# A change to a kernel

A Trainium2 kernel in raw Bass for eight cores. Each change is traced through the code before it is run; then its result is given, and at the end why.

## The inputs

From the reference program:

~~~python
D_MODEL = 2048
BATCH = 8
SEQ = 2048
DEPTH = 1
CHUNK = 64
SUB_CHUNK = 16
N_SUB = CHUNK // SUB_CHUNK
A_HEADS = 8
A_HEAD_DIM = 128
A_WIDTH = A_HEADS * A_HEAD_DIM
B_HEADS = 4
B_KEY_DIM = 128
B_VAL_DIM = 256
B_KEY_WIDTH = B_HEADS * B_KEY_DIM
B_VAL_WIDTH = B_HEADS * B_VAL_DIM
GK_RANK = 16
GATE_LOGIT_NORMALIZER = 16.0
IN_WIDTH = 4 * A_WIDTH + 2 * B_KEY_WIDTH + 2 * B_VAL_WIDTH + GK_RANK + 2 * D_MODEL
FFN_HIDDEN = -(-(8 * D_MODEL) // (3 * 256)) * 256
N_MOD = 6
EPS = 1e-6
kernel_name = "hgrn2_gla_parallel_hybrid_adaln"
def setup_inputs(seed: int = 0) -> dict:
    key = jax.random.key(seed)
    ks = jax.random.split(key, 20)
    D, L = D_MODEL, DEPTH
    def nrm(k, shape, s):
        return jax.random.normal(k, shape, jnp.float32) * s
    return {
        "x": nrm(ks[0], (BATCH, SEQ, D), 1.0),
        "c": nrm(ks[1], (BATCH, D), 1.0),
        "w_ada": nrm(ks[2], (L, D, N_MOD * D), 0.5 * D ** -0.5),
        "b_ada": nrm(ks[3], (L, N_MOD * D), 0.01),
        "norm1_w": 1.0 + nrm(ks[4], (L, D), 0.02),
        "w_in": nrm(ks[5], (L, D, IN_WIDTH), D ** -0.5),
        "w_gk2": nrm(ks[6], (L, GK_RANK, B_KEY_WIDTH), GK_RANK ** -0.5),
        "b_gk2": nrm(ks[7], (L, B_KEY_WIDTH), 0.01),
        "lb_param": nrm(ks[8], (L + 1, A_WIDTH), 0.5),
        "a_norm_w": 1.0 + nrm(ks[9], (L, A_HEAD_DIM), 0.02),
        "b_norm_w": 1.0 + nrm(ks[10], (L, B_VAL_DIM), 0.02),
        "w_up_a": nrm(ks[11], (L, A_WIDTH, D), A_WIDTH ** -0.5),
        "w_up_b": nrm(ks[12], (L, B_VAL_WIDTH, D), B_VAL_WIDTH ** -0.5),
        "w_o": nrm(ks[13], (L, D, D), D ** -0.5),
        "norm2_w": 1.0 + nrm(ks[14], (L, D), 0.02),
        "w_ffn_in": nrm(ks[15], (L, D, 2 * FFN_HIDDEN), D ** -0.5),
        "w_ffn_out": nrm(ks[16], (L, FFN_HIDDEN, D), FFN_HIDDEN ** -0.5),
        "final_norm_w": 1.0 + nrm(ks[17], (D,), 0.02),
    }
~~~

## The kernel

This version passes the check below. Parts that the changes do not touch are left out, as marked.

~~~python
import numpy as np
import concourse.bass as bass
import concourse.mybir as mybir
from concourse.bass_utils import run_bass_kernel_spmd
from contextlib import ExitStack
F32 = mybir.dt.float32
BF16 = mybir.dt.bfloat16
AF = mybir.ActivationFunctionType
ALU = mybir.AluOpType
D = 2048
T = 2048
ST = 1024
# ... lines 13 to 19 stand in the diff
SM_NF = 128
SM_LB0 = 144
SM_LB1 = 152
# ... lines 23 to 27 left out
HEADS = [('B', 0), ('A', 0), ('A', 1), ('B', 1), ('A', 2), ('A', 3), ('B', 2), ('A', 4), ('A', 5), ('B', 3), ('A', 6), ('A', 7)]
NSTEP = {'A': 8, 'B': 12, 'C': 8}
TAIL = {
# ... lines 31 to 37 stand in the diff
        self.h = h
        self.name = name
        self.n = 0
        self.marks = {}
    def up(self, key=None, by=1):
        self.n += by
        if key is not None:
            self.marks[key] = self.n
        return by
    def at(self, key):
        return self.marks.get(key, 1) if Count.counting else self.marks[key]
# ... lines 49 to 52 left out
        self.at = {}
class NoIns:
    def then_inc(self, sem, by=1):
        return self
class NoEngine:
    def wait_ge(self, sem, value):
        return None
# ... lines 60 to 63 left out
    def activation(self, *a, **k):
        return NoIns()
# ... lines 66 to 69 left out
    def scalar_tensor_tensor(self, *a, **k):
        return NoIns()
# ... lines 72 to 74 left out
        return NoIns()
    def memset(self, *a, **k):
        return NoIns()
# ... lines 78 to 84 stand in the diff
    smalls_d = din("smalls", [128, NSM])
    wgk2_d = din("wgk2", [128, 512])
    cst_d = din("cst", [128, 128 + 512 + 1024 + 512])
    w_ada_d = din("w_ada_l", [96, 128, 2048])
# ... lines 89 to 97 left out
    with es:
        R1b = es.enter_context(nc.sbuf_tensor("R1", [128, 64 * KB // 4], F32))
        R23b = es.enter_context(nc.sbuf_tensor("R23", [128, 94 * KB // 4], F32))
        WRb = es.enter_context(nc.sbuf_tensor("WR", [128, NSLOT * 4 * KB // 4], F32))
        CSb = es.enter_context(nc.sbuf_tensor("CS", [128, 21 * KB // 4], F32))
        PBb = es.enter_context(nc.psum_tensor("PB", [128, 4096], F32))
        def mem(base, off, n, dt, parts=128):
            size = n * (2 if dt == BF16 else 4)
            ap = base[0:parts, off // 4:(off + size) // 4]
# ... lines 107 to 109 left out
        def r23(off, n, dt, parts=128):
            return mem(R23b, off, n, dt, parts)
        def cs(off, n, dt, parts=128):
            return mem(CSb, off, n, dt, parts)
# ... lines 114 to 123 left out
        mod = cs(o, 96, F32); o += 384
        a1 = cs(o, 16, F32); o += 64
        a2 = cs(o, 16, F32); o += 64
# ... lines 127 to 141 left out
        def sm(c0, n=1):
            return smalls[:, c0:c0 + n]
# ... lines 144 to 210 left out
        def bank(b):
            return PBb[:, b * 512:(b + 1) * 512]
# ... lines 213 to 215 left out
        B_T, B_A, B_S, B_O = 4, 5, 6, 7
# ... lines 217 to 220 left out
        full = {b: sem(f"bank_full_{b}") for b in range(4, 8)}
        free = {b: sem(f"bank_read_{b}") for b in range(4, 8)}
        pe_sq = sem("squares_added")
        pe_ada = sem("modulation_part_done")
# ... lines 225 to 231 left out
        dve_mod = sem("modulation_columns_written")
# ... lines 233 to 246 left out
        wsem = [es.enter_context(nc.semaphore(f"weights_landed_{i}")) for i in range(NSLOT)]
# ... lines 248 to 268 left out
        def wait_evicted(e, key):
            u = pd.at[key]
            e.wait_ge(free_pd[pair_of(u)].h, level(u))
        def read_of(key):
            return free_pd[pair_of(pd.at[key])]
        def bank_use(b, key):
            banks[b].n += 1
            banks[b].at[key] = banks[b].n
        def wait_bank_free(e, b):
            if banks[b].n > 1:
                e.wait_ge(free[b].h, banks[b].n - 1)
        def wait_bank_read(e, b, key):
            e.wait_ge(free[b].h, banks[b].at[key])
# ... lines 282 to 289 left out
        def wait_loaded(e, key):
            i = ring.at.get(key, 0)
            e.wait_ge(wsem[i % NSLOT], 16 * (i // NSLOT + 1))
# ... lines 293 to 312 left out
        def pe_seven(e, key, prev, w1, w2, X, read_c, t1):
# ... lines 314 to 319 left out
            def part(name, out, lhs, rhs, first):
# ... lines 321 to 354 left out
        def pe_up(e, name, s, fc, hf, chunks):
# ... lines 356 to 362 left out
            ins.then_inc(full[4 + hf].h, full[4 + hf].up(key))
# ... lines 364 to 367 left out
        def pe_ada_part(e, blk, kq, c, sem_, key):
            wait_loaded(e, ('ada', blk, kq))
            w = slot_ap(('ada', blk, kq), 2048)
            for j in range(4):
                kc = kq * 4 + j
                ins = e.matmul(PBb[32 * j:32 * j + 32, c:c + 512], condw[:, kc * 32:kc * 32 + 32], w[:, j * 512:(j + 1) * 512],
                               start=kq == 0, stop=kq == 3)
            if kq < 3:
                ins.then_inc(pe_ada.h, pe_ada.up(('ada', blk, kq)))
            else:
                ins.then_inc(sem_.h, sem_.up(key))
        def pe_ada_turn(e, blk, out, sem_, key):
            rb = row_of(blk)
            for j in range(4):
                ins = e.matmul(out[:, j:j + 1], rb[:, j * 128:(j + 1) * 128], one_f, start=True, stop=True)
            ins.then_inc(sem_.h, sem_.up(key))
        def row_of(blk):
            return rowbuf[blk % 2 if blk < 8 else 0]
# ... lines 386 to 390 left out
        def pe_turn_pd(e, blk):
            wait_evicted(e, ('ada', blk))
# ... lines 393 to 419 left out
        def pe_transposes(e, src, key):
# ... lines 421 to 424 left out
            ins.then_inc(full[B_T].h, full[B_T].up(key))
        def pe_step(e, s, i, step):
# ... lines 427 to 436 left out
            elif step[0] == 'A':
# ... lines 438 to 449 left out
                ins.then_inc(full[B_A].h, full[B_A].up((step, s, i)))
            elif step[:2] == 'KV':
# ... lines 452 to 454 left out
                wait_bank_free(e, B_S)
                wait_bank_free(e, B_O)
# ... lines 457 to 464 left out
                ins.then_inc(full[B_O].h, full[B_O].up((step, s, i)))
            elif step[0] == 'O':
# ... lines 467 to 484 left out
                ins.then_inc(full[B_A].h, full[B_A].up((step, s, i)))
            elif step[0] == 'N':
# ... lines 487 to 493 left out
                ins.then_inc(full[nb].h, full[nb].up((step, s, i)))
        def kv_place(C, c, ci):
            if C == 64:
                return (B_S, B_O)[c % 2], ci // 2, c // 2, 64 * (c % 2), 64
            return (B_S, B_O)[ci // 2], ci % 2, c, 0, 128
        def pe_heads(e, s):
# ... lines 500 to 510 left out
            for i, (kind, h) in enumerate(HEADS):
                for slot in range(NSTEP[kind]):
# ... lines 513 to 518 left out
                    if s == 0 and (i, slot) in ADA_AT:
                        pe_ada_pd(e, blk)
                    elif s == 0 and (i, slot - 1) in ADA_AT:
                        pe_turn_pd(e, blk)
                        blk += 1
        def pe_merge(e, s):
# ... lines 525 to 537 left out
            back(0)
            back(1)
            for fc in range(2, 16):
# ... lines 541 to 565 stand in the diff
                    pe_half(e, ('o', s, fc, hf), ('o', s, fc), mg, hf,
                            each=(lambda kc: e.wait_ge(dve_mg.h, dve_mg.at(('mg', s, kc)))) if fc == 0 and hf == 0 else None)
                if fc > 0:
# ... lines 569 to 587 left out
        def wait_banks_45(e):
            e.wait_ge(free[B_T].h, banks[B_T].n)
            e.wait_ge(free[B_A].h, banks[B_A].n)
        def wait_banks_67(e):
            e.wait_ge(free[B_S].h, banks[B_S].n)
            e.wait_ge(free[B_O].h, banks[B_O].n)
        def pe_ffn(e, s, before):
# ... lines 595 to 603 left out
            def add_input():
                while todo:
                    c = todo.pop()
                    e.wait_ge(act_sq.h, act_sq.at(('n', c)))
                    pe_squares(e, slot_ap(('x', s + 1, 0, c), 1024), B_S, ('n', c), c == 0, c == 15)
            def ahead():
                for k in pull:
                    if k == 0:
                        wait_banks_67(e)
                    add_input()
                    if k < 16:
                        todo.append(k)
                    return
            for q in range(4):
# ... lines 618 to 624 stand in the diff
                            jj = q * 11 + kc
                            if jj < 3:
                                wait_evicted(e, ('fu', s, jj, hf))
# ... lines 628 to 633 stand in the diff
                            e.wait_ge(act_norm.h, act_norm.at(('rsD', s, 1)))
                        if fc > 0:
                            e.wait_ge(act_sq.h, act_sq.at(('g', s, fc - 1)))
# ... lines 637 to 733 left out
        def act_gk_low(e, s):
# ... lines 735 to 738 left out
            e.activation(out=gkl, in_=PBb[:, c:c + 1024], func=AF.Copy).then_inc(read_of(key).h, read_of(key).up(by=2))
        def act_step(e, s, i, step):
            S = set_of(i)
            dv, ne, C, nch = geom(i)
            if step in ('V0', 'V1', 'T1', 'K'):
                key = ('K', s, i) if step == 'T1' else (step, s, i)
                e.wait_ge(full[B_T].h, full[B_T].at(key))
                dst = S.VT[int(step[1])] if step[0] == 'V' else S.KT
                e.activation(out=dst, in_=pt_bf, func=AF.Copy).then_inc(free[B_T].h, free[B_T].up())
            elif step[0] == 'O':
# ... lines 749 to 756 left out
                e.wait_ge(full[B_A].h, full[B_A].at((step, s, i)))
                e.activation(out=o_sb[ec if ne > 1 else hf], in_=bank(B_A), func=AF.Copy).then_inc(act_tail.h, act_tail.up(('o', s, i, hf, ec)))
                e.activation(out=S.SQ[ec], in_=bank(B_A), func=AF.Square).then_inc(free[B_A].h, free[B_A].up())
            elif step[0] == 'N':
# ... lines 761 to 766 left out
                e.wait_ge(full[nb].h, full[nb].at((step, s, i)))
                e.activation(out=rstd_t, in_=bank(nb), func=AF.Ln, bias=EPS, scale=1.0 / dv).then_inc(free[nb].h, free[nb].up())
                wait_bank_read(e, nb, (step, s, i))
                e.activation(out=rstd_t, in_=rstd_t, func=AF.Exp, scale=-0.5).then_inc(act_tail.h, act_tail.up(('rstd', s, i, hf)))
        def act_heads(e, s):
            blk = 8
            for i, (kind, h) in enumerate(HEADS):
                for slot in range(NSTEP[kind]):
# ... lines 775 to 780 left out
                    if s == 0 and (i, slot) in ADA_AT:
                        act_row_pd(e, blk)
                        blk += 1
        def act_row_pd(e, blk):
            key = ('ada', blk)
            wait_product(e, key)
            c = (pd.at[key] % 4) * 512
            e.activation(out=row_of(blk), in_=PBb[:, c:c + 512], func=AF.Copy).then_inc(read_of(key).h, read_of(key).up())
        def act_merge(e, s):
            def sigmoid(name, fc):
# ... lines 791 to 793 left out
                elif fc == 0 and name == 'ma':
# ... lines 795 to 800 left out
            def gates7(fc):
# ... lines 802 to 804 left out
                elif fc == 2:
# ... lines 806 to 817 left out
            for slot in range(8):
                if slot in (2, 4, 6):
                    sigmoid(('ma', 'mb')[(slot // 2 - 1) % 2], (slot // 2 - 1) // 2)
                for step in TAIL['A'][slot]:
# ... lines 822 to 837 stand in the diff
        def act_out(e, s):
            for fc in range(10):
                if fc >= 2:
# ... lines 841 to 852 left out
        def act_norm2(e, s, hf, n):
            for _ in range(n):
                k = norm2_at.get(('act', s, hf), 0)
                norm2_at[('act', s, hf)] = k + 1
                if k == 0:
                    e.wait_ge(pe_sq.h, pe_sq.at(('o', s, 15, hf)))
                    act_rsqrt(e, H(rsD, hf), bank(B_T + hf), D, ('rsD', s, hf))
                elif k <= 16:
                    e.wait_ge(dve_res.h, dve_res.at(('tm', s, hf, k - 1)))
                    e.activation(out=H(h2[k - 1], hf), in_=tmE[(k - 1) % 4], func=AF.Identity, bias=col(mod, 48 + k - 1),
                                 scale=col(a2, k - 1)).then_inc(act_h.h, act_h.up(('h2', s, hf, k - 1)))
        def act_ffn(e, s):
# ... lines 865 to 881 left out
            def gate7(jj):
                X, key = seven_f, ('f', s, jj)
                if jj == 3:
                    wait_evicted(e, ('fu', s, 2, 1))
                elif jj > 4:
                    e.wait_ge(dve_seven.h, dve_seven.at((('f', s, jj - 2), 'out2')))
                act_p1(e, key, X.U2[jj % 2])
                e.wait_ge(product7.h, product7.at((key, 'P2')))
                if jj > 3:
                    e.wait_ge(dve_seven.h, dve_seven.at((('f', s, jj - 1), 'c21')))
                e.activation(out=sgA, in_=seven_bank(key, 0), func=AF.Silu).then_inc(act_seven.h, act_seven.up((key, 'c11')))
                e.wait_ge(dve_seven.h, dve_seven.at((key, 'c12')))
                e.activation(out=X.U2[jj % 2], in_=seven_bank(key, 3), func=AF.Silu).then_inc(act_seven.h, act_seven.up((key, 'c12')))
            one = iter(range(17)) if s + 1 < NST else iter(())
            two = iter(range(17, 33)) if s + 1 < NST else iter(())
            def ahead(parts):
                for k in parts:
                    if k < 16:
                        wait_loaded(e, ('x', s + 1, 0, k))
                        e.activation(out=slot_ap(('x', s + 1, 0, k), 1024), in_=slot_ap(('x', s + 1, 0, k), 1024, F32), func=AF.Square).then_inc(act_sq.h, act_sq.up(('n', k)))
                    elif k == 16:
                        e.wait_ge(pe_sq.h, pe_sq.at(('n', 15)))
                        act_rsqrt(e, pr, pr, D, ('rsN', s + 1))
                    else:
                        c = k - 17
                        e.wait_ge(dve_x.h, dve_x.at(('n', c)))
                        e.activation(out=hT[c], in_=slot_ap(('x', s + 1, 1, c), 1024, F32), func=AF.Identity, bias=col(mod, c),
                                     scale=col(a1, c)).then_inc(act_h.h, act_h.up(('h', s + 1, c)))
# ... lines 910 to 917 stand in the diff
                            e.wait_ge(pe_sq.h, pe_sq.at(('g', s, fc - 2)))
                        wait_evicted(e, ('fo', s, 3, fc, 1))
                        e.activation(out=sqG[fc % 2], in_=xres[fc], func=AF.Square).then_inc(act_sq.h, act_sq.up(('g', s, fc)))
                        ahead(two)
# ... lines 922 to 925 left out
        def scalar_program(e):
            e.wait_ge(csem['smalls'], 16)
            e.wait_ge(dve_small.h, dve_small.at('ones'))
            e.activation(out=condw.rearrange("p (k w) -> p k w", w=32)[:, :, 0:1], in_=sm(SM_CT, 16).rearrange("p (k o) -> p k o", o=1),
# ... lines 930 to 936 left out
            e.activation(out=nanw, in_=sm(SM_ANW), func=AF.Identity, scale=-1.0).then_inc(act_small.h, act_small.up('nanw'))
            e.activation(out=nbgk, in_=sm(SM_BGK, 4), func=AF.Identity, scale=-1.0).then_inc(act_small.h, act_small.up('nbgk'))
# ... lines 939 to 948 left out
            e.wait_ge(dve_mod.h, dve_mod.at('a1'))
            for c in range(0, 16, 2):
                e.wait_ge(dve_x.h, dve_x.at(('a', c)))
                e.activation(out=hT[c], in_=xall[c], func=AF.Identity, bias=col(mod, c), scale=col(a1, c)).then_inc(
# ... lines 953 to 960 left out
        def dve_turn(e, blk, src, rd):
            e.tensor_tensor(out=mod[:, 4 * blk:4 * blk + 4], in0=src, in1=sm(SM_BADA + 4 * blk, 4), op=ALU.add).then_inc(rd.h, rd.up())
# ... lines 963 to 967 left out
        def dve_front_part(e, s, i, slot):
# ... lines 969 to 971 left out
            if kind == 'A':
                if slot == 3:
                    for f in range(2):
                        wait_evicted(e, ('f', s, i, f))
                        e.tensor_scalar(out=H(F0, f), in0=H(F0, f), scalar1=col(fsc, h), scalar2=col(fof, h), op0=ALU.mult, op1=ALU.add).then_inc(
# ... lines 977 to 981 left out
                elif slot == 6:
                    for f in range(2):
                        e.wait_ge(act_front.h, act_front.at(('em', s, i, f)))
                        e.scalar_tensor_tensor(out=H(S.P, f), in0=H(F0, f), scalar=1.0, in1=H(F4, f), op0=ALU.subtract, op1=ALU.mult).then_inc(
                            dve_front.h, dve_front.up(('p', s, i, f)))
                    dve_decayed(e, s, i, 64)
                    for f in range(2):
                        wait_evicted(e, ('q', s, i, f))
                        e.tensor_tensor(out=H(S.Q, f), in0=H(F5, f), in1=H(F3, f), op=ALU.mult).then_inc(
                            dve_front.h, dve_front.up(('q', s, i, f)))
            else:
                if slot == 3:
# ... lines 994 to 996 left out
                    for f in range(2):
                        dve_self(e, dve_front)
                        v4 = H(F2, f).rearrange("p (b two t) -> p b two t", two=2, t=64)
                        e.tensor_tensor(out=v4[:, :, 1, :], in0=v4[:, :, 1, :], in1=v4[:, :, 0, 63:64].broadcast_to([128, 4, 64]),
                                        op=ALU.add).then_inc(dve_front.h, dve_front.up(('scan', s, i, f)))
                elif slot in (4, 5):
# ... lines 1003 to 1005 left out
                    e.tensor_tensor(out=H(S.P, hf), in0=pd_ap(key), in1=H(F4, hf), op=ALU.mult).then_inc(read_of(key).h, read_of(key).up())
                elif slot in (6, 7):
# ... lines 1008 to 1012 left out
                    e.scalar_tensor_tensor(out=H(S.Q, hf), in0=pd_ap(key), scalar=128.0 ** -0.5, in1=H(F3, hf), op0=ALU.mult, op1=ALU.mult).then_inc(
# ... lines 1014 to 1018 left out
        def dve_decayed(e, s, i, C):
# ... lines 1020 to 1023 left out
            for f in range(2):
# ... lines 1025 to 1028 left out
                e.tensor_tensor(out=chunks(H(S.KD, f)), in0=chunks(H(S.P, f)), in1=end.broadcast_to([128, nch, C]), op=ALU.mult).then_inc(
# ... lines 1030 to 1032 left out
        def dve_step(e, s, i, step):
            S = set_of(i)
            dv, ne, C, nch = geom(i)
            if step[0] == 'A':
                hf = int(step[1])
                e.wait_ge(full[B_A].h, full[B_A].at((step, s, i)))
                e.tensor_tensor(out=mask_buf(i, hf), in0=bank(B_A), in1=m2 if C == 64 else m128, op=ALU.mult).then_inc(free[B_A].h, free[B_A].up())
            elif step[:2] == 'KV':
# ... lines 1041 to 1045 left out
                e.wait_ge(full[B_O].h, full[B_O].at((step, s, i)))
# ... lines 1047 to 1051 left out
                for ci in range(nch):
# ... lines 1053 to 1055 left out
                    ins = e.scalar_tensor_tensor(out=state(ci + 1), in0=state(ci), scalar=col(S.ebl, c), in1=bank(bk)[:, sl * dv:(sl + 1) * dv],
                                                 op0=ALU.mult, op1=ALU.add)
                    if last[bk] == ci:
                        ins.then_inc(free[bk].h, free[bk].up())
# ... lines 1060 to 1068 left out
        def dve_norm(e, s, i, hf):
# ... lines 1070 to 1072 left out
            for ec in range(ne):
                e.wait_ge(act_tail.h, act_tail.at(('rstd', s, i, hf)))
                dve_self(e, dve_y)
                e.tensor_tensor(out=t_t, in0=o_sb[ec if ne > 1 else hf], in1=rstd_t, op=ALU.mult).then_inc(dve_y.h, dve_y.up())
                dve_self(e, dve_y)
                wait_evicted(e, ('g%d' % ec, s, i, 1))
                nw = nanw if kind == 'A' else col(sm(SM_BNW, 2), ec)
                y = yT[h] if kind == 'A' else yT[8 + 2 * h + ec]
                e.scalar_tensor_tensor(out=H(y, hf), in0=t_t, scalar=nw, in1=H(S.G[ec], hf), op0=ALU.mult, op1=ALU.mult).then_inc(
                    dve_y.h, dve_y.up(('y', s, i, hf, ec)))
        def dve_heads(e, s):
            blk = 8
            due = []
            for i, (kind, h) in enumerate(HEADS):
                for slot in range(NSTEP[kind]):
# ... lines 1088 to 1093 left out
                    if i > 0:
                        for step in TAIL[HEADS[i - 1][0]][slot] if slot < 8 else ():
                            dve_step(e, s, i - 1, step)
                            if step[0] == 'N':
# ... lines 1098 to 1107 stand in the diff
        def dve_s(e, key, w1, w2, X, name):
            a11, a12 = slot_ap(w1, 2048)[:, 0:1024], slot_ap(w1, 2048)[:, 1024:2048]
            a21, a22 = slot_ap(w2, 2048)[:, 0:1024], slot_ap(w2, 2048)[:, 1024:2048]
# ... lines 1111 to 1114 left out
            elif name == 'S1':
                out, x, y, op = a21, a21, a22, ALU.add
                e.wait_ge(dve_sum.h, dve_sum.at((key, 'S3')))
            elif name == 'S2':
# ... lines 1119 to 1124 left out
        def dve_u2(e, key, X, n):
            e.wait_ge(act_seven.h, act_seven.at((key, 'p1')))
            e.wait_ge(product7.h, product7.at((key, 'P6')))
            e.tensor_tensor(out=X.U2[n % 2], in0=seven_bank(key, 1), in1=X.U2[n % 2], op=ALU.add).then_inc(dve_seven.h, dve_seven.up((key, 'u2')))
        def dve_u3(e, key, X, n):
            e.wait_ge(product7.h, product7.at((key, 'P7')))
            dve_self(e, dve_seven)
            e.tensor_tensor(out=X.U3, in0=seven_bank(key, 2), in1=X.U2[n % 2], op=ALU.add).then_inc(dve_seven.h, dve_seven.up((key, 'u3')))
        def dve_c22(e, key, X):
            e.wait_ge(product7.h, product7.at((key, 'P5')))
            e.wait_ge(dve_seven.h, dve_seven.at((key, 'u3')))
            e.tensor_tensor(out=X.U3, in0=seven_bank(key, 3), in1=X.U3, op=ALU.add).then_inc(dve_seven.h, dve_seven.up((key, 'c22')))
        def dve_c21(e, key, X, n, mark):
            e.wait_ge(product7.h, product7.at((key, 'P4')))
            e.tensor_tensor(out=seven_bank(key, 2), in0=seven_bank(key, 2), in1=X.U2[n % 2], op=ALU.add).then_inc(dve_seven.h, dve_seven.up((key, mark)))
        def dve_c12(e, key, X, n):
            e.wait_ge(product7.h, product7.at((key, 'P3')))
            e.tensor_tensor(out=seven_bank(key, 3), in0=seven_bank(key, 3), in1=X.U2[n % 2], op=ALU.add).then_inc(dve_seven.h, dve_seven.up((key, 'c12')))
# ... lines 1143 to 1159 left out
        def dve_merge(e, s):
            due = []
            for slot in range(8):
                while due:
                    dve_norm(e, s, *due.pop(0))
                for step in TAIL['A'][slot]:
                    dve_step(e, s, 11, step)
                    if step[0] == 'N':
                        due.append((11, int(step[1])))
            def up(name, fc):
                for hf in range(2):
                    dst = H(Fw[2 * (fc % 3) + (name == 'ub')], hf)
                    if fc < 2:
                        wait_evicted(e, ('mb' if name == 'ub' else 'ma', s, fc, 1))
                    else:
                        e.wait_ge(act_seven.h, act_seven.at((('m', s, fc), 'c12')))
                    key = (name, s, fc, hf)
                    e.wait_ge(full[4 + hf].h, full[4 + hf].at(key))
                    e.tensor_tensor(out=dst, in0=bank(4 + hf), in1=dst, op=ALU.mult).then_inc(free[4 + hf].h, free[4 + hf].up())
            def merged(fc):
# ... lines 1180 to 1182 left out
                e.tensor_tensor(out=mg[fc], in0=Fw[2 * (fc % 3)], in1=Fw[2 * (fc % 3) + 1], op=ALU.add).then_inc(
# ... lines 1184 to 1190 left out
            dve_t(e, key, X, 'T2', X.WT['T3'], X.W11, ALU.add)
# ... lines 1192 to 1201 left out
            for fc in range(2, 16):
                dve_gates7(e, s, fc)
                if fc > 2:
# ... lines 1205 to 1220 stand in the diff
                wait_product(e, ('o', s, fc, 1))
                key = ('o', s, fc, 0)
                e.wait_ge(xsem[fc], 16 * (s + 2))
                e.scalar_tensor_tensor(out=xres[fc], in0=pd_ap(key, 1024), scalar=gt, in1=xres[fc], op0=ALU.mult, op1=ALU.add).then_inc(
                    read_of(key).h, read_of(key).up(by=2))
            else:
# ... lines 1227 to 1229 left out
                e.scalar_tensor_tensor(out=H(xres[fc], hf), in0=pd_ap(key), scalar=gt, in1=H(xres[fc], hf), op0=ALU.mult, op1=ALU.add).then_inc(
                    read_of(key).h, read_of(key).up())
        def dve_norm2(e, s, hf, n):
            for _ in range(n):
                k = norm2_at.get(('dve', s, hf), 0)
                norm2_at[('dve', s, hf)] = k + 1
                if 1 <= k <= 16:
# ... lines 1237 to 1242 left out
                    e.tensor_tensor(out=tmE[c % 4], in0=H(xres[c], hf), in1=H(rsD, hf), op=ALU.mult).then_inc(dve_res.h, dve_res.up(('tm', s, hf, c)))
        def dve_ffn(e, s):
            def times(j, hf=None):
                if hf is None:
# ... lines 1247 to 1249 left out
                    e.tensor_tensor(out=actT[j % 11], in0=pd_ap(key, 1024), in1=sg, op=ALU.mult).then_inc(read_of(key).h, read_of(key).up(by=2))
                else:
# ... lines 1252 to 1254 left out
                    e.tensor_tensor(out=H(actT[j], hf), in0=pd_ap(key), in1=H(sg, hf), op=ALU.mult).then_inc(read_of(key).h, read_of(key).up())
            X = seven_f
            first = ('f', s, 3)
            def sums(jj, *names):
                for name in names:
                    dve_s(e, ('f', s, jj), ('fg', s, jj), ('fu', s, jj), X, name)
            def out2(jj):
                key = ('f', s, jj)
                e.wait_ge(act_seven.h, act_seven.at((key, 'c12')))
                e.wait_ge(dve_seven.h, dve_seven.at((key, 'c22')))
                e.tensor_tensor(out=H(actT[jj % 11], 1), in0=X.U3, in1=X.U2[jj % 2], op=ALU.mult).then_inc(dve_seven.h, dve_seven.up((key, 'out2')))
            def pair7(jj, begins, ends):
# ... lines 1267 to 1270 left out
                sums(jj, 'S4')
                dve_u3(e, key, X, jj)
                if not ends:
                    sums(jj + 1, 'S3', 'S1')
                dve_c22(e, key, X)
                if not ends:
                    sums(jj + 1, 'S2')
                dve_c21(e, key, X, jj, 'c21 sum')
                e.wait_ge(act_seven.h, act_seven.at((key, 'c11')))
                e.wait_ge(dve_seven.h, dve_seven.n)
                e.tensor_tensor(out=H(actT[jj % 11], 0), in0=seven_bank(key, 2), in1=sgA, op=ALU.mult).then_inc(dve_seven.h, dve_seven.up((key, 'c21')))
                dve_c12(e, key, X, jj)
                if ends:
                    out2(jj)
            for hf in range(2):
                for t in range(6):
# ... lines 1287 to 1290 left out
                    elif t == 1:
                        e.wait_ge(act_h.h, act_h.at(('h2', s, 1, 15)))
                        dve_t(e, first, X, 'T3', X.W22, X.W12, ALU.subtract)
                    elif t == 2:
                        e.wait_ge(dve_sum.h, dve_sum.at((first, 'T3')))
                        dve_t(e, first, X, 'T2', X.WT['T3'], X.W11, ALU.add)
                    elif t == 3:
                        e.wait_ge(dve_sum.h, dve_sum.at((first, 'T2')))
                        dve_t(e, first, X, 'T4', X.W21, X.WT['T2'], ALU.subtract)
                    elif t == 4:
                        sums(3, 'S3', 'S1', 'S2')
                    elif t == 5:
                        dve_t(e, first, X, 'T1', X.W12, X.W11, ALU.subtract)
            pull = iter(range(16)) if s + 1 < NST else iter(())
            def ahead():
                for c in pull:
                    if c == 0:
                        e.wait_ge(act_norm.h, act_norm.at(('rsN', s + 1)))
                    wait_loaded(e, ('x', s + 1, 1, c))
                    xc = slot_ap(('x', s + 1, 1, c), 1024, F32)
                    e.tensor_tensor(out=xc, in0=xc, in1=pr, op=ALU.mult).then_inc(dve_x.h, dve_x.up(('n', c)))
                    return
# ... lines 1313 to 1320 stand in the diff
                    if q < 3 and fc == 14:
                        sums(q * 11 + 11, 'S3', 'S1', 'S2')
                    if q == 3:
                        ahead()
            e.wait_ge(act_norm.h, act_norm.at(('rsG', s)))
            for fc in range(16):
                wait_evicted(e, ('fo', s, 3, fc, 1))
                e.scalar_tensor_tensor(out=xres[fc], in0=xres[fc], scalar=sm(SM_NF + fc), in1=rsG, op0=ALU.mult, op1=ALU.mult).then_inc(
                    dve_out.h, dve_out.up(('out', s, fc)))
        def vector_program(e):
# ... lines 1331 to 1336 left out
            e.tensor_tensor(out=lbt, in0=sm(SM_LB0, 8), in1=sm(SM_LB1, 8), op=ALU.subtract).then_inc(dve_small.h, dve_small.up('lbt'))
            e.wait_ge(act_small.h, act_small.at('fsc'))
            e.tensor_tensor(out=fof, in0=lb, in1=fsc, op=ALU.add).then_inc(dve_small.h, dve_small.up('fof'))
# ... lines 1340 to 1342 left out
            wait_evicted(e, ('turn', 7))
            wait_evicted(e, ('turn', 6))
            e.scalar_tensor_tensor(out=a1, in0=mod[:, 16:32], scalar=1.0, in1=sm(SM_N1, 16), op0=ALU.add, op1=ALU.mult).then_inc(
                dve_mod.h, dve_mod.up('a1'))
            e.wait_ge(act_norm.h, act_norm.at(('rsA',)))
            for c in range(16):
                e.tensor_tensor(out=xall[c], in0=xall[c], in1=rsA, op=ALU.mult).then_inc(dve_x.h, dve_x.up(('a', c)))
            dve_self(e, dve_mod)
            for c in range(1, 16, 2):
                e.wait_ge(dve_x.h, dve_x.at(('a', c)))
                e.tensor_scalar(out=hT[c], in0=xall[c], scalar1=col(a1, c), scalar2=col(mod, c), op0=ALU.mult, op1=ALU.add).then_inc(
# ... lines 1354 to 1370 left out
        def load(e, key, src, n, sem_, last, dt=BF16):
            i = ring.n
            ring.n += 1
            ring.at[key] = i
            if i >= NSLOT:
                c, k = through[i - NSLOT]
                e.wait_ge(c.h, c.at(k))
            e.dma_start(out=slot_ap(key, n, dt), in_=src).then_inc(wsem[i % NSLOT], 16)
            through.append((sem_, last))
        def load_seven(e, key, src, of):
            load(e, key, src, 2048, product7, (of, 'P3'))
        def load_up(e, key, src):
            load(e, key, src, 1024, full[5], (*key, 1))
        def load_tile(e, key, src, n=2048):
            last = (*key, 1)
            load(e, key, src, n, full_pd[pair_of(pd.at[last])], last)
        def load_ada(e, blk, sem_, key):
            for kq in range(4):
                load(e, ('ada', blk, kq), w_ada_d[blk * 4 + kq], 2048, pe_ada if kq < 3 else sem_, ('ada', blk, kq) if kq < 3 else key)
        def gpsimd_program(e):
# ... lines 1391 to 1394 left out
            for blk in range(8):
                load_ada(e, blk, full_pd[pair_of(pd.at[('ada', blk)])], ('ada', blk))
            for s in range(NST):
                blk = 8
                for i, (kind, h) in enumerate(HEADS):
# ... lines 1400 to 1403 left out
                    for n, (name, at) in enumerate(tiles):
                        load_tile(e, (name, s, i), w_in_d[at])
                        if s == 0 and (i, 2 * n) in ADA_AT:
                            load_ada(e, blk, full_pd[pair_of(pd.at[('ada', blk)])], ('ada', blk))
# ... lines 1408 to 1415 left out
                back(1)
                for fc in range(2, 16):
                    load_seven(e, ('ma', s, fc), w_in_d[56 + fc], ('m', s, fc))
# ... lines 1419 to 1428 stand in the diff
                one = iter(range(17)) if s + 1 < NST else iter(())
                two = iter(range(17, 33)) if s + 1 < NST else iter(())
                def ahead(parts):
                    for k in parts:
                        if k < 16:
                            load(e, ('x', s + 1, 0, k), xT[k, :, (s + 1) * ST:(s + 2) * ST], 1024, pe_sq, ('n', k), F32)
                        elif k > 16:
                            c = k - 17
                            load(e, ('x', s + 1, 1, c), xT[c, :, (s + 1) * ST:(s + 2) * ST], 1024, act_h, ('h', s + 1, c), F32)
                        return
                for t in range(6):
                    load_tile(e, (('fg', 'fu')[t % 2], s, t // 2), w_fi_d[(t % 2) * 44 + t // 2])
                for q in range(4):
                    for j in range(3 if q == 0 else 0, 11):
# ... lines 1443 to 1449 stand in the diff
                            ahead(two)
        def sync_program(e):
# ... lines 1452 to 1456 left out
            for s in range(NST):
# ... lines 1458 to 1461 left out
                for fc in range(8, 16):
                    if fc == 8:
                        e.wait_ge(full[5].h, full[5].at(('ua', s, 15, 1)))
# ... lines 1465 to 1553 left out
~~~

## The check

Each version is built for the chip and then run in the instruction-level simulator with its race detector on. The run must end, and the outputs must be finite and agree with the reference within bounds. A version can fail by a data race, a semaphore race, a deadlock, NaN or inf, wrong values, a read of memory that it has not written, or a refusal by the build. The simulator fills memory that was never written with NaN and refuses most reads of bytes that still belong to an earlier tile.

## Change 1, to the kernel above

~~~diff
--- before.py
+++ after.py
@@ -13,7 +13,7 @@
 NST = T // ST
 EPS = 1e-6
 KB = 1024
-NSLOT = 7
+NSLOT = 10
 SM_BADA = 0
 SM_N1 = 96
 SM_N2 = 112
@@ -31,7 +31,20 @@
     'A': [['T1'], ['A0', 'KV0'], ['A1'], ['O00', 'KV1'], ['N0'], ['O10'], ['N1'], []],
     'B': [['A0', 'KV0'], ['A1'], ['O00'], ['O01', 'KV1'], ['N0'], ['O10'], ['O11'], ['N1']],
 }
-ADA_AT = [(1, 0), (2, 0), (3, 0), (3, 8), (4, 0), (5, 0), (6, 0), (6, 8), (7, 0), (8, 0), (9, 0), (9, 8), (10, 0)]
+ADA_AT = [(1, 0), (2, 4), (3, 8), (5, 0), (6, 4), (7, 4), (9, 0), (10, 0)]
+def ada_steps(blk, counts):
+    steps, n = {}, 0
+    for at, parts in counts:
+        mine = steps.setdefault(at, [])
+        for _ in range(parts):
+            if n % 4 == 0 and n > 0:
+                mine.append(('turn', blk + n // 4 - 1))
+            mine.append(('part', blk + n // 4, n % 4))
+            n += 1
+    mine.append(('turn', blk + n // 4 - 1))
+    return steps
+ADA_MERGE = ada_steps(16, [(2, 2), (3, 2)] + [(fc, 1) for fc in range(4, 16)] + [(16, 0)])
+ADA_FFN = ada_steps(20, [(j, 2) for j in range(3, 11)] + [(11, 0)])
 OWN = {'A': {6: ['V0']}, 'B': {8: ['V0'], 9: ['V1'], 10: ['K']}, 'C': {}}
 class Count:
     def __init__(self, h, name):
@@ -78,7 +91,7 @@
     def dma_start(self, *a, **k):
         return NoIns()
 def build_nc():
-    nc = bass.Bass("TRN2", target_bir_lowering=False)
+    nc = bass.Bass("TRN2", target_bir_lowering=False, dynamic_dma_scratch_size=4096)
     def din(name, shape):
         return nc.dram_tensor(name, list(shape), F32, kind="ExternalInput").ap()
     xT = din("xT", [16, 128, T])
@@ -541,25 +554,47 @@
                 pe_seven(e, ('m', s, fc), ('m', s, fc - 1) if fc > 2 else None, ('ma', s, fc), ('mb', s, fc), seven_m, act_seven, fc == 2)
                 if fc > 2:
                     back(fc - 1)
-                    if s == 0:
-                        pe_ada_merge(e, fc)
+                if s == 0:
+                    pe_ada_steps(e, ADA_MERGE[fc])
             back(15)
             if s == 0:
-                pe_ada_merge(e, 16)
-        def ada_merge(fc):
-            return 21 + (fc - 4) // 4, (fc - 4) % 4
-        def pe_ada_merge(e, fc):
-            blk, kq = ada_merge(fc)
-            if fc > 4 and kq == 0:
-                bank_use(B_O, ('turn', blk - 1))
-                wait_bank_free(e, B_O)
-                wait_bank_read(e, B_S, ('ada', blk - 1))
-                pe_ada_turn(e, blk - 1, bank(B_O), full[B_O], ('turn', blk - 1))
-            if 4 <= fc < 16:
-                if kq == 0:
-                    bank_use(B_S, ('ada', blk))
-                    wait_bank_free(e, B_S)
-                pe_ada_part(e, blk, kq, B_S * 512, full[B_S], ('ada', blk))
+                pe_ada_steps(e, ADA_MERGE[16])
+        def pe_ada_steps(e, steps):
+            for step in steps:
+                blk = step[1]
+                if step[0] == 'turn':
+                    bank_use(B_O, ('turn', blk))
+                    wait_bank_free(e, B_O)
+                    wait_bank_read(e, B_S, ('ada', blk))
+                    pe_ada_turn(e, blk, bank(B_O), full[B_O], ('turn', blk))
+                else:
+                    kq = step[2]
+                    if kq == 0:
+                        bank_use(B_S, ('ada', blk))
+                        wait_bank_free(e, B_S)
+                    pe_ada_part(e, blk, kq, B_S * 512, full[B_S], ('ada', blk))
+        def act_ada_steps(e, steps):
+            for step in steps:
+                if step[0] == 'turn':
+                    blk = step[1]
+                    e.wait_ge(full[B_S].h, full[B_S].at(('ada', blk)))
+                    e.activation(out=row_of(blk), in_=bank(B_S), func=AF.Copy).then_inc(free[B_S].h, free[B_S].up())
+        def dve_ada_steps(e, steps):
+            for step in steps:
+                if step[0] == 'turn':
+                    blk = step[1]
+                    e.wait_ge(full[B_O].h, full[B_O].at(('turn', blk)))
+                    dve_turn(e, blk, bank(B_O)[:, 0:4], free[B_O])
+                    if blk == 19:
+                        wait_bank_read(e, B_O, ('turn', blk))
+                        e.scalar_tensor_tensor(out=a2, in0=mod[:, 64:80], scalar=1.0, in1=sm(SM_N2, 16), op0=ALU.add, op1=ALU.mult).then_inc(
+                            dve_mod.h, dve_mod.up('a2'))
+        def load_ada_steps(e, steps):
+            for step in steps:
+                if step[0] == 'part':
+                    _, blk, kq = step
+                    load(e, ('ada', blk, kq), w_ada_d[blk * 4 + kq], 2048, pe_ada if kq < 3 else full[B_S],
+                         ('ada', blk, kq) if kq < 3 else ('ada', blk))
         def pe_out(e, s):
             for fc in range(10):
                 for hf in range(2):
@@ -618,7 +653,10 @@
                 for j in range(3 if q == 0 else 0, 11):
                     jj = q * 11 + j
                     pe_seven(e, ('f', s, jj), ('f', s, jj - 1) if j > 0 and jj > 3 else None, ('fg', s, jj), ('fu', s, jj), seven_f, dve_seven, jj == 3)
-                    ahead()
+                    if q > 0:
+                        ahead()
+                    elif s == 0:
+                        pe_ada_steps(e, ADA_FFN[jj])
                 for fc in range(16):
                     for hf in range(2):
                         def hidden(kc, q=q, hf=hf):
@@ -628,6 +666,8 @@
                             else:
                                 e.wait_ge(dve_seven.h, dve_seven.at((('f', s, jj), ('c21', 'out2')[hf])))
                         pe_half(e, ('fo', s, q, fc, hf), ('fo', s, q, fc), actT, hf, each=hidden if fc == 0 else None)
+                    if s == 0 and q == 0 and fc == 1:
+                        pe_ada_steps(e, ADA_FFN[11])
                     add_input()
                     if q == 3:
                         if fc == 1:
@@ -822,16 +862,11 @@
                     act_step(e, s, 11, step)
             sigmoid('mb', 1)
             for fc in range(2, 16):
-                if s == 0 and fc > 4 and ada_merge(fc)[1] == 0:
-                    act_row_merge(e, ada_merge(fc)[0] - 1)
+                if s == 0:
+                    act_ada_steps(e, ADA_MERGE[fc])
                 gates7(fc)
             if s == 0:
-                act_row_merge(e, 23)
-        def act_row_merge(e, blk):
-            if blk > 21:
-                e.wait_ge(full[B_O].h, full[B_O].at(('turn', blk - 1)))
-            e.wait_ge(full[B_S].h, full[B_S].at(('ada', blk)))
-            e.activation(out=row_of(blk), in_=bank(B_S), func=AF.Copy).then_inc(free[B_S].h, free[B_S].up())
+                act_ada_steps(e, ADA_MERGE[16])
         def act_p1(e, key, dst):
             e.wait_ge(product7.h, product7.at((key, 'P1')))
             e.activation(out=dst, in_=seven_bank(key, 0), func=AF.Copy).then_inc(act_seven.h, act_seven.up((key, 'p1')))
@@ -910,8 +945,13 @@
                     return
             for q in range(4):
                 for j in range(3 if q == 0 else 0, 11):
+                    if q == 0 and s == 0:
+                        act_ada_steps(e, ADA_FFN[j])
                     gate7(q * 11 + j)
-                    ahead(one)
+                    if q > 0:
+                        ahead(one)
+                if q == 0 and s == 0:
+                    act_ada_steps(e, ADA_FFN[11])
                 for fc in range(16):
                     if q == 3:
                         if fc >= 2:
@@ -1098,10 +1138,6 @@
                                 due.append((i - 1, int(step[1])))
                     if s == 0 and (i, slot - 1) in ADA_AT:
                         dve_turn_pd(e, blk)
-                        if blk == 19:
-                            wait_evicted(e, ('turn', blk))
-                            e.scalar_tensor_tensor(out=a2, in0=mod[:, 64:80], scalar=1.0, in1=sm(SM_N2, 16), op0=ALU.add, op1=ALU.mult).then_inc(
-                                dve_mod.h, dve_mod.up('a2'))
                         blk += 1
         def dve_t(e, key, X, name, a, b, op):
             e.tensor_tensor(out=X.WT[name], in0=a, in1=b, op=op).then_inc(dve_sum.h, dve_sum.up((key, name)))
@@ -1205,16 +1241,13 @@
                     up('ub', fc - 1)
                     up('ua', fc - 1)
                     merged(fc - 1)
-                if s == 0 and fc > 4 and ada_merge(fc)[1] == 0:
-                    dve_turn_merge(e, ada_merge(fc)[0] - 1)
+                if s == 0:
+                    dve_ada_steps(e, ADA_MERGE[fc])
             up('ub', 15)
             up('ua', 15)
             merged(15)
             if s == 0:
-                dve_turn_merge(e, 23)
-        def dve_turn_merge(e, blk):
-            e.wait_ge(full[B_O].h, full[B_O].at(('turn', blk)))
-            dve_turn(e, blk, bank(B_O)[:, 0:4], free[B_O])
+                dve_ada_steps(e, ADA_MERGE[16])
         def dve_out_part(e, s, fc, hf):
             gt = col(mod, 32 + fc)
             if fc < 10:
@@ -1313,8 +1346,14 @@
             for q in range(4):
                 for j in range(3 if q == 0 else 0, 11):
                     pair7(q * 11 + j, j == 0 or q * 11 + j == 3, j == 10)
+                    if q == 0 and s == 0:
+                        dve_ada_steps(e, ADA_FFN[j])
                 for fc in range(16):
                     wait_product(e, ('fo', s, q, fc, 1))
+                    if s == 0 and q == 0 and fc == 2:
+                        dve_ada_steps(e, ADA_FFN[11])
+                    if s == 0 and q == 0 and fc % 4 == 0:
+                        wait_bank_read(e, B_O, ('turn', 20 + fc // 4))
                     key = ('fo', s, q, fc, 0)
                     e.scalar_tensor_tensor(out=xres[fc], in0=pd_ap(key, 1024), scalar=col(mod, 80 + fc), in1=xres[fc], op0=ALU.mult, op1=ALU.add).then_inc(
                         read_of(key).h, read_of(key).up(by=2))
@@ -1419,10 +1458,8 @@
                     load_seven(e, ('mb', s, fc), w_in_d[72 + fc], ('m', s, fc))
                     if fc > 2:
                         back(fc - 1)
-                    if s == 0 and fc >= 4:
-                        blk, kq = ada_merge(fc)
-                        load(e, ('ada', blk, kq), w_ada_d[blk * 4 + kq], 2048, pe_ada if kq < 3 else full[B_S],
-                             ('ada', blk, kq) if kq < 3 else ('ada', blk))
+                    if s == 0:
+                        load_ada_steps(e, ADA_MERGE[fc])
                 back(15)
                 for fc in range(16):
                     load_tile(e, ('o', s, fc), w_o_d[fc])
@@ -1443,7 +1480,10 @@
                         jj = q * 11 + j
                         load_seven(e, ('fg', s, jj), w_fi_d[jj], ('f', s, jj))
                         load_seven(e, ('fu', s, jj), w_fi_d[44 + jj], ('f', s, jj))
-                        ahead(one)
+                        if q > 0:
+                            ahead(one)
+                        elif s == 0:
+                            load_ada_steps(e, ADA_FFN[jj])
                     for fc in range(16):
                         load_tile(e, ('fo', s, q, fc), w_fo_d[fc, :, q * 1408:(q + 1) * 1408], 1408)
                         if q == 3:
~~~

### Trace

1. The hunks in order.
 - `NSLOT` 7 to 10: the weight ring `WR` and `wsem`.
 - `ADA_AT` 13 to 8 entries; `ada_steps`, `ADA_MERGE` and `ADA_FFN` are new.
 - `dynamic_dma_scratch_size=4096` in the `Bass` call.
 - PE merge: `pe_ada_steps` on `B_S`/`B_O` from fc 2; matching Act, DVE and load helpers.
 - PE FFN: modulation parts in q 0, `ahead()` only for q > 0, last turn after fc 1.
 - Act merge and FFN: row copies; the wait on `('turn', blk - 1)` goes.
 - DVE heads: `a2` leaves; DVE merge and FFN: turns, with waits on `free[B_O]`.
 - gpsimd: loads follow the same tables.

2. Space. In bytes: R1 65536, R23 96256, WR 40960, CS 21504; the sum is 224256. The Trainium skill's SBUF page gives 224 KiB active, 229376, less the DMA scratch. With 4096 scratch, about 225,100 remain, about 850 spare. Before: 211968 of about 212,800, also about 850 spare. Three more semaphores are small against the 256 on the core, of which some are reserved.

3. Does a 4 KiB scratch hold the SWDGE descriptors? A load is 128 rows of up to 8 KiB over 16 engines, about nine descriptors a side per engine; at 16 bytes each that is small. Nothing printed makes a larger burst, and the ring bounds the outstanding weight loads to ten.

4. Tables by hand. `ADA_MERGE`: fc 2 has parts (16,0),(16,1); fc 3 (16,2),(16,3); fc 4 turn 16, part (17,0); fc 8 turn 17, (18,0); fc 12 turn 18, (19,0); fc 15 (19,3); key 16 has turn 19. `ADA_FFN`: j 3 (20,0),(20,1); j 5 turn 20, (21,0),(21,1); j 7 turn 21; j 9 turn 22; j 10 (23,2),(23,3); key 11 turn 23. Heads give 8 to 15. All of 8..23 occurs once.

5. Columns. Block b writes `mod[:, 4b:4b+4]`. Blocks 8..15 fill 32..63 in the heads, before the gate `32 + fc` and shift `48 + k - 1` are read. `a2` reads 64:80, blocks 16..19; it now follows turn 19 with `wait_bank_read(e, B_O, ('turn', blk))`. Its readers in `act_norm2` wait for `('tm', ...)`, issued later on the FIFO Vector queue. Gate 80 + fc needs block 20 + fc//4: at fc 0, 4, 8, 12 DVE waits for turns 20, 21, 22, 23, and turn 23 was issued at fc 2. No read precedes its column's write.

6. Removed Act wait. Every block from 8 on uses `rowbuf[0]`. May Act write row 17 while PE still reads row 16 in turn 16? Act waits for `full[B_S]` at `('ada', 17)`, raised by part (17,3) at fc 7; turn 16 was issued at fc 4. The skill's TensorE page says matmuls complete in program order, so the read is over. Row 16 against turn 15 and row 20 against turn 19 have the same order.

7. Banks in the merge. Part (16,0) at fc 2 does `bank_use(B_S, ...)` and `wait_bank_free`, so it waits for the last head's reader; DVE and Act issue their tail slots before fc 2. At fc 4 turn 16 waits for the previous `B_O` reader and for Act's copy. Each use has one `full` and one `free` increment: Act for the row, DVE for the turn. Part (17,0) waits for row 16's read of `B_S`.

8. Deadlock in the merge? Act stops before `gates7(4)` for ada 16, which PE finishes at fc 3 after `back(2)`. That back needs DVE's `up` of fc 1 and 2, which needs `gates7(2)`, already issued. DVE's turn 16 follows `merged(3)`; PE's turn follows `back(3)`, and DVE's evictions for it come earlier. At key 16 all three have finished fc 15. No cycle.

9. FFN q 0. At jj 5 Act copies row 20 before `gate7(5)`; ada 20 was completed by PE after seven 4. PE's turn follows seven 5; DVE's turn follows `pair7(5)`, which has issued everything seven 5 needs. At the end, Act copies row 23 after `gate7(10)`, PE turns after fc 1, and DVE reads it after the fc 2 product, having evicted fc 0 and 1. Banks 6 and 7 served the next input's squares beside these same sevens, so the sevens do not own them; `wait_banks_67` at q 1 counts turn 23 too.

10. Ring order. FFN loads per jj are fg, fu, two parts; PE uses them in that order. `pair7(jj)` needs fu(jj+1), whose slot belonged ten loads earlier to a part of jj-2, consumed before seven(jj-1). In the merge the order is ma, mb, back, parts on both sides.

11. Moved `ahead`. `one` has 17 items and q 1, 2 offer 22 calls. Item 16 falls at jj 27; PE adds square 15 there, Act having issued it at jj 26. `rsN` is needed at q 3.

12. Heads positions. (2,4), (3,8), (6,4), (7,4) leave slot+1 in range (8 or 12), and 2n reaches 4 and 8. Parity holds: hf0, ada, hf1, turn is four units. At (6,4), a B head, k hf0 is read by DVE and ada by Act in one pair. Could a wait be met by the wrong one? `level` is left out. The earlier (1,0) already paired q hf1, read by Act, with a DVE turn, and DVE waited on q afterwards, and that version passes. PE's turn likely also waits for k hf0 at DVE slot 4, issued before slot 5; the Act lines that make F4 are left out.

13. Lifetime. `condw` and `rowbuf[0]` are now used in the first FFN, after `h2` and `actT` are written. Their placements are left out; no printed line shows an overlap. The index 0 for all later blocks is consistent with a lasting buffer, though it does not prove one.

14. Weighing. No printed line leads to a failure. The riskiest new access is Act's write of `rowbuf[0]` for blocks 17 on without the old wait, closed by `e.wait_ge(full[B_S].h, full[B_S].at(('ada', blk)))` and PE order. The residue is the unseen placement of `rowbuf` and `condw`, which would give a data race or wrong values. A pass is the forecast.

Verdict before the run: it passes the check (chance of passing: 75 in 100).

### Result

The version passed the check. It also gave the right result on a Trainium2 chip.

## Why change 1 passed

A near version deadlocked:

~~~text
DeadlockException: Deadlock detected!
simulate(): machine quiescent with 5 timeline(s) still parked — deadlock:
  Core 0: ACT waits for PE, PE waits for ACT.
  Core 0: ACT is stuck at I-22452 (EventSemaphore, just before kernel.py:581): bank_full_6 (Sem106) is 16 and must be >= 17. PE I-6583 (Matmult, kernel.py:386) would add 1, but comes 41 instructions after I-6542, where PE is stuck; 15 more instructions would add to it.
[cut]
~~~

From that version to this one:

~~~diff
--- before.py
+++ after.py
@@ -45,5 +45,5 @@
     return steps
 ADA_MERGE = ada_steps(16, [(2, 2), (3, 2)] + [(fc, 1) for fc in range(4, 16)] + [(16, 0)])
-ADA_FFN = ada_steps(20, [(3, 3), (4, 3), (5, 2), (6, 2), (7, 2), (8, 2), (9, 2), (10, 0)])
+ADA_FFN = ada_steps(20, [(j, 2) for j in range(3, 11)] + [(11, 0)])
 OWN = {'A': {6: ['V0']}, 'B': {8: ['V0'], 9: ['V1'], 10: ['K']}, 'C': {}}
 class Count:
@@ -667,4 +667,6 @@
                                 e.wait_ge(dve_seven.h, dve_seven.at((('f', s, jj), ('c21', 'out2')[hf])))
                         pe_half(e, ('fo', s, q, fc, hf), ('fo', s, q, fc), actT, hf, each=hidden if fc == 0 else None)
+                    if s == 0 and q == 0 and fc == 1:
+                        pe_ada_steps(e, ADA_FFN[11])
                     add_input()
                     if q == 3:
@@ -949,4 +951,6 @@
                     if q > 0:
                         ahead(one)
+                if q == 0 and s == 0:
+                    act_ada_steps(e, ADA_FFN[11])
                 for fc in range(16):
                     if q == 3:
@@ -1347,4 +1351,6 @@
                 for fc in range(16):
                     wait_product(e, ('fo', s, q, fc, 1))
+                    if s == 0 and q == 0 and fc == 2:
+                        dve_ada_steps(e, ADA_FFN[11])
                     if s == 0 and q == 0 and fc % 4 == 0:
                         wait_bank_read(e, B_O, ('turn', 20 + fc // 4))
~~~

The easiest place to break is the order of `act_ada_steps` and `gate7` in the first FFN. Act runs `act_ada_steps(e, ADA_FFN[j])` before `gate7(q * 11 + j)`, while PE runs its parts of that table entry after `pe_seven` of the same trip. A block must therefore be complete in an earlier trip than its turn. `[(j, 2) for j in range(3, 11)]` keeps this: block 20 gets two parts at trip 3 and two at trip 4, and its turn falls at trip 5.

The near version had `(3, 3), (4, 3)`. Trip 4 then holds part (20,3), turn 20, (21,0), (21,1). Act waits at trip 4 for a part that PE issues only after `pe_seven` of trip 4, while that product likely waits for Act's `act_p1` in `gate7(4)`. The body of `pe_seven` is left out, but the message says "PE waits for ACT".

`bank_full_6` is `full[B_S]`; it stands at 16, and the matmul that would add 1 comes 41 instructions after PE's stop. Block 20 is the only block in that table with its last part and turn in one trip. Two parts per trip push turn 23 past trip 10, hence key 11: PE after fc 1, Act after `gate7(10)`, DVE at fc 2. The rule comes from the code's issue order; the message confirms it.

The trace in hindsight. The forecast was right. Step 9 decided it: "At jj 5 Act copies row 20 before `gate7(5)`; ada 20 was completed by PE after seven 4" is the order that the near version broke. Step 8 closes the same order in the merge, and step 4's tables recount correctly. Step 12 rested on the left-out `level` and head-slot lines, and step 13 on the left-out placement of `condw` and `rowbuf`; the pass settles both doubts for the simulator, and the chip run gave the right result. Step 3's claim that a 4096-byte scratch suffices was an estimate without a printed rule for the ring; the result supports it for these loads.

To carry over. When work is interleaved by a table that one engine runs before its main step and another after it, check that no table entry makes the first engine wait for something the second produces in that same entry.
